# A change to a kernel

A Trainium2 kernel in raw Bass. Each change is traced through the code before it is run; then its result is given, and at the end why.

## The inputs

From the reference program:

~~~python
D_MODEL = 1024
BATCH = 1
SEQ = 256
DEPTH = 1
CONV_DIM = 1024
CONV_WIDTH = 3
DIFF_HEADS = 8
DIFF_HEAD_DIM = 64
DIFF_V_DIM = 2 * DIFF_HEAD_DIM
Q_BLOCK = 128
N_BUCKETS = 32
MAX_DISTANCE = 128
MEM_LEN = 256
CROSS_HEADS = 4
CROSS_HEAD_DIM = D_MODEL // CROSS_HEADS
PEER_HEADS = 8
N_KEYS = 128
N_EXPERTS = N_KEYS * N_KEYS
PEER_TOPK = 16
PEER_DK = 256
PEER_DK_HALF = PEER_DK // 2
PEER_CHUNK = 128
IN_SPLITS = [CONV_DIM, CONV_DIM, CONV_DIM,
             DIFF_HEADS * 2 * DIFF_HEAD_DIM,
             DIFF_HEADS * 2 * DIFF_HEAD_DIM,
             DIFF_HEADS * DIFF_V_DIM,
             D_MODEL, D_MODEL]
IN_COLS = sum(IN_SPLITS)
DEPTH_2 = 2
N_A = DEPTH_2 // 2
N_B = DEPTH_2 - N_A
HEAD_DIM = 64
MIX_WIDTH = D_MODEL
MEM_HEADS = 4
MEM_WIDTH = MEM_HEADS * HEAD_DIM
MAIN_WIDTH = MIX_WIDTH - MEM_WIDTH
POOL_WINDOWS = (2, 4, 8, 16)
POOL_GROUPS = len(POOL_WINDOWS)
POOL_GROUP_DIM = MAIN_WIDTH // POOL_GROUPS
SWA_Q_HEADS = MAIN_WIDTH // HEAD_DIM
WINDOW = 128
def setup_inputs(seed=0):
    out = dict(first_inputs(seed))
    for name, value in second_inputs(seed + 1).items():
        if name != "x":
            out[name + "_2"] = value
    return out
def setup_inputs(seed=0):
    import zlib
    import numpy as np
    out = dict(_drawn_inputs(seed))
    spreads = {}
    factors = {'lambda_q1': 5.273,
     'lambda_k2': 8.0,
     'subln_g': 6.29,
     'norm_cross_g': 8.0,
     'norm_mem_g': 8.0,
     'norm_ffn_g': 8.0,
     'w_pq': 3.941,
     'sub_keys': 3.964,
     'peer_u': 4.354,
     'peer_v': 3.938,
     'norm_mix_2': 4.254,
     'pool_scale_2': 4.228,
     'kv_norm_2': 8.0,
     'k_norm_2': 8.0,
     'q_norm_2': 23.104,
     'mem_norm_2': 8.0,
     'mem_q_norm_2': 8.0,
     'mem_k_norm_2': 8.0,
     'sinks_2': 64.0,
     'norm_mlp_2': 5.459}
    for name, (base, spread) in spreads.items():
        noise = np.random.default_rng([zlib.crc32(name.encode()), seed]).standard_normal(out[name].shape)
        drawn = base * np.exp(spread * noise) if base else spread * noise
        out[name] = __import__('jax').numpy.asarray(drawn.astype(out[name].dtype))
    for name, factor in factors.items():
        out[name] = (out[name] * factor).astype(out[name].dtype)
    return out
~~~

## The kernel

This version passes the check below. Parts that the changes do not touch are left out, as marked.

~~~python
import math
from contextlib import ExitStack
import numpy as np
import concourse.bass as bass
from concourse import mybir
F32 = mybir.dt.float32
F32R = mybir.dt.float32r
I32 = mybir.dt.int32
U32 = mybir.dt.uint32
ALU = mybir.AluOpType
ACT = mybir.ActivationFunctionType
AX = mybir.AxisListType
P = 128
D = 1024
S = 256
KC = D // P
TB = S // P
CW = 512
HEADS = 8
HD = 64
# ... lines 21 to 26 left out
PAIRS = PH * TOPK
# ... lines 28 to 30 left out
POOL_WINDOWS = (2, 4, 8, 16)
# ... lines 32 to 53 left out
CHUNKS = (["q", "q", "k", "k", "v", "v", "cx", "cx", "cc", "cc", "cb", "cb", "gc", "gc", "ga", "ga"]
          + ["ck", "ck", "cv", "cv", "cout", "cout", "aout", "aout", "mixo", "mixo"]
          + ["cq", "cq", "co", "co", "pq", "pq", "pq", "pq"]
          + ["mkva", "mkvb", "ina", "ina", "outa", "outa"] + ["upa"] * 8 + ["downa"] * 8
          + ["kvb", "inb", "inb", "outb", "outb"] + ["upb"] * 8 + ["downb"] * 8)
NCHUNK = len(CHUNKS)
NHALF = 2 * NCHUNK
WIDE = ("v", "cv", "mixo", "co", "outa", "outb", "downa", "downb")
MEMORY = ("mkva", "mkvb")
PAIRED = ("q", "k", "cx", "ck", "cq", "upa", "upb")
# ... lines 64 to 69 stand in the diff
SPARE = 2 * CHUNKS.index("pq") % RAW
def ring():
    first, later = 2 * CHUNKS.index("pq"), 2 * CHUNKS.index("ina")
    slot, turn, before = [], [], []
# ... lines 74 to 86 left out
ROOT_LATER = ("cross", "ffn", "mlpa", "mixb", "mlpb")
ROOTED = [n for n in FIRST_CHUNK if n not in ROOT_LATER]
# ... lines 89 to 94 left out
def plan():
    lin, last, misc, early = {}, {}, {}, {}
    lin_uses, misc_uses = [0] * 4, [0] * 4
    def place(where, uses, key, bank=None):
        bank = len(where) % 4 if bank is None else bank
        where[key] = 4 * uses[bank] + bank
        uses[bank] += 1
# ... lines 102 to 136 left out
    def m(*name):
        place(misc, misc_uses, name, len(misc) % 2 if name[0] == "sc" else None)
# ... lines 139 to 145 left out
        for key in between:
# ... lines 147 to 173 left out
    for h in range(PH):
        m("sc", h)
    for l in "ab":
        for j in range(4):
# ... lines 178 to 184 stand in the diff
    norm("mlpa")
    norm("mixb")
    m("kr")
    for j in range(2):
# ... lines 189 to 192 left out
    return lin, last, misc, early
def build(nc, x_in, mem_in, mem2_in, wstream, experts, vecs_in, bc_in, final_g, rel_in, keys_in, pool_in,
          consts_in, onehot_in, cnt_in, scratch, out):
    LIN, LAST, MISC, EARLY = plan()
    ctx = ExitStack()
    with ctx:
# ... lines 199 to 201 left out
        def sem(name):
            sems[name] = ctx.enter_context(nc.semaphore(name))
            return sems[name]
# ... lines 205 to 210 left out
        op_hi, op_lo = op[:, 0], op[:, 1]
# ... lines 212 to 218 left out
        ident = consts[:, 0:P]
        mean128 = consts[:, P:2 * P]
        mean64 = consts[:, 2 * P:3 * P]
        iota16 = consts[:, 3 * P:3 * P + TOPK]
        def part(at, *shape):
            n = int(np.prod(shape))
            v = arena[:, at:at + n]
            if len(shape) == 2:
                v = v.rearrange("p (a b) -> p a b", a=shape[0])
            if len(shape) == 3:
                v = v.rearrange("p (a b c) -> p a b c", a=shape[0], b=shape[1])
            if len(shape) == 4:
                v = v.rearrange("p (a b c d) -> p a b c d", a=shape[0], b=shape[1], c=shape[2])
            return v
        prob = part(18432, 4, TB, S)
        prob_t = part(20480, 2, 2 * S)
        root_diag = part(18432, TB, P)
# ... lines 236 to 243 left out
        bias = part(14336, HEADS, S)
# ... lines 245 to 252 left out
        junk = part(16384, KC, S)
# ... lines 254 to 256 left out
        keys = raw[:, SPARE, :, :].rearrange("p a (b k) -> p (a b) k", b=2)
        rows = part(0, GSLOTS, 2 * D)
        score = part(16384, TB, 2 * PH, NKEYS)
        staged = [part(at, 2, S) for at in 2 * [19456, 19968] + 2 * [16384, 16896]]
# ... lines 261 to 266 stand in the diff
        raw2 = part(13568, KC, S)
        q_swa = part(0, 2, KC, S)
        k_swa = part(4096, 2, S)
        sqk = part(13568, 4, S)
# ... lines 271 to 273 left out
        query_root = part(17664, 4, 8)
# ... lines 275 to 278 left out
        gfin = part(16384, D)
        x_gained = part(17408, D)
# ... lines 281 to 312 left out
        small = sb("small", [P, 16])
# ... lines 314 to 319 left out
        norm_hi = sem("norm_hi")
        norm_lo = sem("norm_lo")
# ... lines 322 to 325 left out
        half_done = sem("half_done")
        first_block_done = sem("first_block_done")
        lin_free = [sem(f"lin_free{i}") for i in range(4)]
        misc_full = sem("misc_full")
        misc_free = [sem(f"misc_free{i}") for i in range(4)]
# ... lines 331 to 341 left out
        scores_ready = sem("scores_ready")
        gfin_in = sem("gfin_in")
        pool_in_s = sem("pool_in_s")
        alibi_in = sem("alibi_in")
# ... lines 346 to 351 stand in the diff
        v_zeros = sem("v_zeros")
        query_gains = sem("query_gains")
        out_s = sem("out_s")
        dve_chain = sem("dve_chain")
# ... lines 356 to 361 left out
        root_ready = sem("root_ready")
# ... lines 363 to 389 left out
        acc_used = sem("acc_used")
# ... lines 391 to 398 left out
        def lin_bank(key):
            return banks[LIN[key] % 4]
        def misc_bank(key):
            return banks[4 + MISC[key] % 4]
        def wait_lin(eng, key):
            if key in EARLY:
                eng.wait_ge(first_block_done, EARLY[key])
            else:
                eng.wait_ge(half_done, LAST[key])
        def wait_misc(eng, key):
            eng.wait_ge(misc_full, MISC_ORDER[key] + 1)
        def empty_lin(ins, key):
            ins.then_inc(lin_free[LIN[key] % 4], 1)
        def empty_misc(ins, key):
            ins.then_inc(misc_free[MISC[key] % 4], 1)
        def lin_emptied(eng, key):
            eng.wait_ge(lin_free[LIN[key] % 4], LIN[key] // 4 + 1)
        def misc_emptied(eng, key):
            eng.wait_ge(misc_free[MISC[key] % 4], MISC[key] // 4 + 1)
        def gain(name):
            a, n = VEC[name]
            return vecs[:, a:a + n]
        NORMS = ["mix", "mem", "mem2", "cross", "ffn", "final", "mixa", "mlpa", "mixb", "mlpb"]
        def stats(n):
            st = stat[:, NORMS.index(n) % 2, :]
            return st[:, 0:4].rearrange("p (t j) -> p t j", t=TB), st[:, 8:10], st[:, 10:12], st[:, 12:14]
# ... lines 425 to 431 left out
        def norm_pairs(n, k=0):
            return 4 * OPERANDS.index((n, k))
# ... lines 434 to 437 left out
        n_units = n_items = 0
        for kind, items, group in (("diff", HEADS, 2), ("cross", CROSS_HEADS, 1), ("mema", MEM_HEADS, 1),
                                   ("swa", SWA_HEADS, 1), ("memb", MEM_HEADS, 1)):
# ... lines 441 to 447 stand in the diff
            ins.then_inc(ready, 1)
        def point(eng, name):
            eng.wait_ge(ready, POINTS.index(name) + 1)
# ... lines 451 to 460 left out
        def _(sp):
            def load(n):
# ... lines 463 to 469 left out
                sp.dma_start(r, wstream[STREAM[n]].rearrange("p (a b) -> p a b", a=KC)).then_inc(landed, 16)
# ... lines 471 to 495 left out
        def _(pool):
            pool.memset(small[:, 14:16], -0.5).then_inc(pool_chain, 1)
            pool.wait_ge(pool_chain, 1)
            def rstd(n, tb=None):
# ... lines 500 to 503 left out
                pool.tensor_tensor(rs[:, c], ms[:, c], small[:, 14:16][:, c], ALU.pow).then_inc(rstd_s, 1)
# ... lines 505 to 528 left out
            for t in (3, 4):
# ... lines 530 to 532 left out
                for level in range(last + 1):
                    dst, src, back = sums[level + 1], sums[level], POOL_WINDOWS[level] // 2
                    pool.tensor_copy(dst[:, t, 0:back], src[:, t, 0:back])
                    step(pool.tensor_tensor(dst[:, t, back:S], src[:, t, back:S], src[:, t, 0:S - back], ALU.add))
                for lo, hi, group in window_parts(t):
                    ins = pool.tensor_tensor(w0[lo:hi, t, :], sums[group + 1][lo:hi, t, :], cnt[lo:hi, t, :], ALU.mult)
# ... lines 539 to 556 left out
        def _(act):
# ... lines 558 to 563 left out
            def high_parts(upto):
                for n in range(halves[0], min(upto, NHALF)):
                    act.wait_ge(raw_in[SLOT[n]], 16 * (TURN[n] + 1))
                    if n >= HI:
                        act.wait_ge(half_done, n - HI + 1)
                    act.activation(w_hi[:, n % HI, :, :], raw[:, SLOT[n], :, :], ACT.Copy).then_inc(hi_ready, 1)
                halves[0] = max(halves[0], upto)
            def product(key):
                high_parts(LAST[key] + 2)
                wait_lin(act, key)
# ... lines 574 to 580 left out
            def high_rows(n, gain_, buf, k=0, tiles=range(4)):
                for j in tiles:
# ... lines 583 to 585 left out
                    for f in range(2):
                        t = 2 * j + f
                        e = act.activation(op_hi[:, buf, t, :], misc_bank(("xT", n, j))[:, f * S:(f + 1) * S], ACT.Copy,
                                           scale=gain(gain_)[:, t:t + 1])
                    e.then_inc(norm_hi, 1)
            def squares_and_rows(n, weight, buf, gain_=None):
                def square(c, tb):
                    lin_emptied(act, (weight, 2 * c + tb))
                    act.activation(junk[:, 4 * tb + 2 * c:4 * tb + 2 * c + 2, :],
                                   x[:, tb, c * CW:(c + 1) * CW].rearrange("p (a b) -> p a b", a=2), ACT.Square,
                                   accum_out=stats(n)[0][:, tb, c:c + 1]).then_inc(squares, 1)
# ... lines 597 to 607 left out
            def exps(kind, u):
# ... lines 609 to 618 left out
                for qb in range(TB):
                    n = seen_keys(kind, qb)
                    scale = {}
                    if kind == "cross":
                        scale = dict(scale=roots_of("cross")[:, qb:qb + 1])
                    if kind in ("mema", "swa", "memb"):
                        scale = dict(scale=query_inv.rearrange("p a b -> p (a b)")[:, query_at(kind, u, qb)])
                    e = act.activation(prob[:, r, qb, 0:n], src[:, qb, 0:n], ACT.Exp, **scale,
                                       bias=nmax[:, r, qb:qb + 1], accum_out=ssum[:, r, qb:qb + 1])
# ... lines 628 to 644 left out
            def attention(kind, items, group, lag, fill=(), between=None, after=None, begun=False):
# ... lines 646 to 651 left out
                for i in range(items):
# ... lines 653 to 660 left out
                    elif after:
                        free_prob(kind, i + lag, group)
                        exps(after, i + lag - items)
                    if i < len(fill) and fill[i]:
# ... lines 665 to 675 stand in the diff
                e = act.activation(dst, src, ACT.Copy, scale=scale) if scale is not None \
                    else act.activation(dst, src, ACT.Copy)
                empty_lin(e, key)
            sum_squares("mix", x, lambda tb: act.wait_ge(x_in_s[tb], 16))
            high_parts(1)
            act.wait_ge(vecs_in_s, 16)
            high_rows("mix", "mix", 0)
            point(act, "zeros")
            for j in range(4):
# ... lines 685 to 688 left out
                chain(act, act.activation(q_half[0:HD, 0, 2 * j:2 * j + 2, :], src[0:HD], ACT.Copy,
                                          scale=HD ** -0.5), act_chain)
                act.activation(q_half[HD:P, 1, 2 * j:2 * j + 2, :], src[HD:P], ACT.Copy, scale=HD ** -0.5)\
                   .then_inc(queries_ready, 1)
            act.wait_ge(squares, squares_of("mix"))
# ... lines 694 to 722 left out
            act.activation(small[:, 2:4], small[:, 0:2], ACT.Exp).then_inc(lam_exps, 1)
# ... lines 724 to 733 left out
            def gate_sigmoid(name, dst):
                for j in range(4):
                    lin_emptied(act, (name, j))
                act.activation(dst[:, :, :], dst[:, :, :], ACT.Sigmoid).then_inc(gates_ready, 1)
# ... lines 738 to 743 left out
            act.activation(sub_mean, means, ACT.Identity, bias=small[0:HEADS, 8:9]).then_inc(sub_means, 1)
# ... lines 745 to 776 left out
            act.sem_inc(gelu_ready, 1)
# ... lines 778 to 797 left out
            def weigh_rows(k):
                s = k % GSLOTS
                act.wait_ge(dot_ready, k + 2)
                act.activation(gact[:, s:s + 2], dots[:, s:s + 2], ACT.Gelu,
                               scale=stats("ffn")[3][:, k // PAIRS:k // PAIRS + 1]).then_inc(gelu_ready, 1)
                act.wait_ge(gelu_ready, k // 2 + 2)
                act.wait_ge(row_free, k + 2)
                for e in range(2):
                    at = k % PAIRS + e
                    act.activation(wact[:, s + e:s + e + 1], gact[:, s + e:s + e + 1], ACT.Copy,
                                   scale=weight[:, k // PAIRS, at:at + 1]).then_inc(wact_ready, 1)
                act.wait_ge(wact_ready, k + 2)
                for e in range(2):
                    act.activation(diag[:, s + e, :], ident, ACT.Copy, scale=wact[:, s + e:s + e + 1])\
                       .then_inc(diag_ready, 1)
            def square_block(n, tb, src, dst):
                act.activation(dst, src, ACT.Square, accum_out=stats(n)[1][:, tb:tb + 1]).then_inc(squares, 1)
            def high_block(tb, j):
                for f in range(2):
# ... lines 817 to 823 stand in the diff
                wait_misc(act, key)
                if l == 1 and j == 0:
                    act.wait_ge(hf_ready, 2)
                for f in range(2):
                    t = 2 * j + f
                    e = act.activation(mem_hi[l][:, t, :], misc_bank(key)[:, f * S:(f + 1) * S], ACT.Copy,
                                       scale=gain("mem2" + "ab"[l])[:, t:t + 1])
                e.then_inc(norm_hi, 1)
# ... lines 832 to 839 left out
            def root_memory(l):
                key = ("mkr", "ab"[l])
                wait_misc(act, key)
                empty_misc(act.activation(mem_root[:, 2 * l:2 * l + 2, :],
                                          misc_bank(key).rearrange("p (a b) -> p a b", a=2), ACT.Sqrt,
                                          bias=small[:, 9:10]), key)
            def memory_work(k):
# ... lines 847 to 863 left out
                if k == 148:
                    act.wait_ge(norm_lo, norm_pairs("mem2", 1) + 4)
# ... lines 866 to 876 left out
            for n in range(TB * PH):
                for j in range(0, TOPK, 2):
# ... lines 879 to 882 left out
                    if n == TB * PH - 1 and j == 10:
                        act.wait_ge(early_turned, 1)
                        for i in range(4):
                            e = high_block(0, i)
                        e.then_inc(early_hi, 1)
                if n == PH - 1:
                    act.dma_start(gfin, bass.AP(final_g.tensor, 0, [[0, P], [1, D]])).then_inc(gfin_in, 16)
                if n == PH:
                    act.wait_ge(acc_used, 2)
                    square_block("final", 0, x[:, 0, :], x_gained)
# ... lines 893 to 908 stand in the diff
                                          bias=small[:, 9:10]), key)
            def mlp(l):
                wt = "up" + l
                for j in range(16):
                    high_parts(LAST[(wt, 2 * j)] + HI)
                    h = hidden[:, 2 * j:2 * j + 2, :]
                    lin_emptied(act, (wt, 2 * j))
                    lin_emptied(act, (wt, 2 * j + 1))
                    chain(act, act.activation(h, h, ACT.Relu), act_chain)
                    act.activation(h, h, ACT.Square).then_inc(hidden_ready, 1)
            def pool_high(g, j):
                t = 3 * g + j
                wait_misc(act, ("pool", g, j))
                act.activation(op_hi[:, 1, t, :], misc_bank(("pool", g, j))[:, 0:S], ACT.Copy,
                               scale=gain("pool")[:, t:t + 1]).then_inc(pool_hi, 1)
# ... lines 924 to 931 left out
            def query_roots(key, j):
                wait_misc(act, key)
                if key[0] == "qr":
                    by_token(key, j, ACT.Sqrt)
                    return
                empty_misc(act.activation(query_root[:, j, :], misc_bank(key)[:, 0:8], ACT.Sqrt,
                                          bias=small[:, 9:10]), key)
            def by_token(key, j, f):
                act.wait_ge(eps_ready, 1)
                for tb in range(TB):
                    c = slice(4 * tb, 4 * tb + 4)
                    e = act.activation(query_root[:, j, c], misc_bank(key)[:, c], f, bias=small[:, tb:tb + 1])
                empty_misc(e, key)
# ... lines 945 to 956 stand in the diff
            pool_high(0, 1)
            exps("mema", 3)
            high_parts(LAST[("ina", 3)] + 1)
# ... lines 960 to 963 left out
            high_parts(LAST[("ina", 3)] + 2)
# ... lines 965 to 978 left out
            for tb in range(TB):
                for c in range(2):
                    e = act.activation(v_swa[:, tb, :, c, c * HD:(c + 1) * HD], v[:, tb, :, c, :], ACT.Copy,
                                       scale=roots_of("mixb")[:, tb:tb + 1])
            empty_lin(e, ("kvb", 1))
            lin_emptied(act, ("kvb", 0))
            act.activation(sqk[:, 0:2, :], k_swa[:, :, :], ACT.Square).then_inc(head_sq, 1)
# ... lines 986 to 1010 left out
        def _(pe):
            state = {"half": 0, "misc": 0}
            def fill_misc(key):
                assert MISC_ORDER[key] == state["misc"], key
                state["misc"] += 1
                j = MISC[key]
                if j >= 4:
                    pe.wait_ge(misc_free[j % 4], j // 4)
                return misc_bank(key)
            def lin_bank_free(key):
                j = LIN[key]
                if j >= 4:
                    pe.wait_ge(lin_free[j % 4], j // 4)
            def half_chunk(by_feature, src, hi_made=None, lo_made=None, first=True, last=True, between=None,
# ... lines 1025 to 1034 left out
                for ks in (range(4), range(4, KC)) if amid else (range(KC),):
                    if amid and ks[0]:
                        amid()
                    for r in range(2):
                        if r and between:
                            between()
                        for turn, (w, a) in enumerate(((hi, op_hi), (lo, op_hi), (hi, op_lo))):
                            if r == 0 and turn == 1:
                                pe.wait_ge(lo_ready, n + 1)
                            for kc in ks:
# ... lines 1045 to 1053 left out
                                mm = pe.matmul(lin_bank(key)[:, tokens_], l, m, start=start, stop=stop,
                                               skip_group_check=bool(amid) or not (first and last))
# ... lines 1056 to 1085 left out
            def paired_half(src, hi_made=None, lo_made=None, amid=None):
# ... lines 1087 to 1091 left out
                for ks in (range(4), range(4, KC)) if amid else (range(KC),):
# ... lines 1093 to 1095 left out
                    for r in range(2):
# ... lines 1097 to 1103 left out
                        for kc in ks:
                            if r == 0 and hi_made:
                                hi_made(kc)
                                pe.matmul(high, hi[:, kc, f], op_hi[:, src, kc, :], start=(kc == 0), stop=False,
                                          skip_group_check=True)
# ... lines 1109 to 1355 left out
            pe.wait_ge(raw_in[SPARE], 16 * SLOT[:2 * CHUNKS.index("pq")].count(SPARE) + 16)
            scores_of_keys(0)
            pe.sem_inc(row_free, GSLOTS)
# ... lines 1359 to 1362 left out
            def turn_block(tb, src):
                mms = []
                for j in range(4):
                    for f in range(2):
                        at = (2 * j + f) * P
                        mm = pe.matmul(misc_bank(("xT", "mixa", j))[:, f * S + tb * P:f * S + (tb + 1) * P],
                                       src[:, at:at + P], root_diag[:, tb, :], start=True, stop=True,
                                       skip_group_check=True)
                    mms.append(mm)
                return mms
            def memory_turns(l):
                for j in range(4):
# ... lines 1375 to 1377 left out
                    if j == 0 and l == 0:
                        pe.wait_ge(raw_in[SPARE], 16 * SLOT[:2 * CHUNKS.index("pq")].count(SPARE) + 32)
                        pe.wait_ge(root_ready, TB * ROOTED.index("mem2") + TB)
                    for tb in range(TB):
# ... lines 1382 to 1385 left out
                        if tb == TB - 1:
                            mm.then_inc(misc_full, 1)
# ... lines 1388 to 1392 left out
            def memory_means(l):
# ... lines 1394 to 1396 left out
                pe.matmul(b, mean64, mem_sq[:, 2 * l:2 * l + 2, :], start=True, stop=True).then_inc(misc_full, 1)
# ... lines 1398 to 1424 left out
            for tb in range(TB):
                sums = row_sums[tb]
                for k in range(tb * PAIRS, (tb + 1) * PAIRS):
                    s = k % GSLOTS
                    at = k % PAIRS
                    pe.wait_ge(diag_ready, k + 1)
                    for n in range(2):
                        mm = pe.matmul(sums[:, n, :], diag[:, s, :], rows[:, s, D + n * CW:D + (n + 1) * CW],
                                       start=(at == 0), stop=(at == PAIRS - 1), skip_group_check=True)
# ... lines 1434 to 1439 stand in the diff
                            fill_misc(("xT", "mixa", j))
                        pe.wait_ge(root_ready, TB * ROOTED.index("mixa") + 1)
                        turn_block(0, x[:, 0, :])[-1].then_inc(early_turned, 1)
            def mlp(l, last_turns, next_norm=None):
# ... lines 1444 to 1446 left out
                for g in range(4):
                    k = dict(first=(g == 0), last=(g == 3))
                    if g == 3 and next_norm:
                        return product_and_norm((g + 1) % 2, "down" + l, next_norm, **split_made(f"hidden{l}{g}"), **k)
# ... lines 1451 to 1461 stand in the diff
                    for f in range(2):
                        at = 4 * tb + 2 * f
                        mm = pe.matmul(b[:, at:at + 2], sq2[:, t0 + f, tb * P:(tb + 1) * P], mean64[:, 0:P:HD],
# ... lines 1465 to 1470 stand in the diff
            half_chunk(True, 0, between=query_means_a)
            half_chunk(True, 0)
            def pool_block(g, j):
                if g == 0 and j == 0:
                    point(pe, "pool0")
# ... lines 1476 to 1485 left out
                mm.then_inc(misc_full, 1)
# ... lines 1487 to 1530 left out
            for c in range(2):
                for tb in range(TB):
                    at = c * S + tb * P
                    mm = pe.matmul(b[:, at:at + P], mean128, root_diag[:, tb, :], start=False, stop=True,
                                   skip_group_check=True)
            mm.then_inc(misc_full, 1)
# ... lines 1537 to 1563 left out
        def _(dve):
            def do(ins):
                chain(dve, ins, dve_chain)
# ... lines 1567 to 1572 left out
            def low_parts(upto):
                for n in range(halves[0], min(upto, NHALF)):
                    dve.wait_ge(hi_ready, n + 1)
                    if n >= LO:
                        dve.wait_ge(half_done, n - LO + 1)
                    dve.tensor_tensor(w_lo[:, n % LO, :, :], raw[:, SLOT[n], :, :],
                                      w_hi[:, n % HI, :, :].bitcast(F32), ALU.subtract).then_inc(lo_ready, 1)
                halves[0] = max(halves[0], upto)
            def product(key):
                low_parts(LAST[key] + 1)
                wait_lin(dve, key)
# ... lines 1584 to 1590 left out
            def rows2(ap):
                return ap.rearrange("p (a b) -> p a b", a=2)
# ... lines 1593 to 1600 left out
            def low_row(n, gain_, buf, j, k=0, last=True):
                dve.wait_ge(norm_hi, norm_pairs(n, k) + j + 1)
                for f in range(2):
                    t = 2 * j + f
                    ins = dve.scalar_tensor_tensor(op_lo[:, buf, t, :], misc_bank(("xT", n, j))[:, f * S:(f + 1) * S],
# ... lines 1606 to 1610 left out
                    dve.sem_inc(misc_free[MISC["xT", n, j] % 4], 1)
# ... lines 1612 to 1627 left out
            def add_piece(weight, j, times=None):
# ... lines 1629 to 1632 left out
                if times is None:
                    ins = dve.tensor_tensor(xs, lin_bank(key), xs, ALU.add)
                else:
                    ins = dve.scalar_tensor_tensor(xs, lin_bank(key), times[:, tb:tb + 1], xs, ALU.mult, ALU.add)
# ... lines 1637 to 1652 left out
            def maxima(kind, u, bias_ap=None, sink=None):
# ... lines 1654 to 1658 left out
                if bias_ap is not None:
                    for qb in range(TB):
                        n = seen_keys(kind, qb)
                        ins = dve.tensor_tensor(prob[:, r, qb, 0:n], b[:, qb, 0:n], bias_ap[:, S - n:S], ALU.add)
# ... lines 1663 to 1671 left out
                if kind == "cross":
                    do(ins)
                    ins = dve.tensor_tensor(nmax[:, r, :], nmax[:, r, :], stats("cross")[3], ALU.mult)
# ... lines 1675 to 1782 left out
            empty_misc(dve.tensor_copy(bias_row, misc_bank(("bias",))[0:8, 0:BIAS_ROW]), ("bias",))
# ... lines 1784 to 1947 left out
            def add_rows(tb):
                dve.wait_ge(row_free, GSLOTS + (tb + 1) * PAIRS)
                for n in range(2):
                    xs = x[:, tb, n * CW:(n + 1) * CW]
                    dve.tensor_tensor(xs, row_sums[tb][:, n, :], xs, ALU.add).then_inc(acc_used, 1)
            def memory_low(l, j):
                key = ("xT", "mem2" + "ab"[l], j)
                dve.wait_ge(norm_hi, norm_pairs("mem2", l) + j + 1)
                if j == 0:
                    dve.wait_ge(hf_ready, 2) if l == 0 else dve.wait_ge(half_done, LAST[("mkva", 1)])
                for f in range(2):
                    t = 2 * j + f
                    ins = dve.scalar_tensor_tensor(mem_lo[l][:, t, :], misc_bank(key)[:, f * S:(f + 1) * S],
                                                   gain("mem2" + "ab"[l])[:, t:t + 1], mem_hi[l][:, t, :].bitcast(F32),
                                                   ALU.mult, ALU.subtract)
                ins.then_inc(norm_lo, 1)
                dve.wait_ge(norm_lo, norm_pairs("mem2", l) + j + 1)
                dve.sem_inc(misc_free[MISC[key] % 4], 1)
# ... lines 1966 to 1971 left out
            def memory_work(k):
# ... lines 1973 to 1977 left out
                if k == 84:
                    low_parts(LAST[("mkva", 1)])
                if k in (89, 91, 93, 95):
                    memory_low(0, (k - 89) // 2)
                if k == 120:
                    low_parts(LAST[("mkvb", 0)])
                if k == 132:
                    low_parts(LAST[("mkvb", 1)])
                if k in (135, 137, 139, 141):
# ... lines 1987 to 1992 stand in the diff
            for h in range(AHEAD):
                dve.wait_ge(scores_ready, h + 1)
                top_experts(0, h)
                low_parts(LAST[("pq", 2 + h)])
            for n in range(TB * PH):
# ... lines 1998 to 2018 left out
                if n == PH + 3:
                    dve.wait_ge(gfin_in, 16)
                    dve.wait_ge(rstd_s, roots_before(("final", 0)) + 1)
                    at_point(dve.scalar_tensor_tensor(x[:, 0, :], x[:, 0, :], stats("final")[3][:, 0:1], gfin,
                                                      ALU.mult, ALU.mult), "h0")
                if n == PH + 4:
                    mean_of_block("mixa", 0, 2)
                if n == PH + 6:
                    dve.wait_ge(rstd_s, roots_before(("mixa", 0)) + 1)
                    dve.tensor_scalar(root_diag[:, 0, :], ident, stats("mixa")[3][:, 0:1], None, ALU.mult)\
                       .then_inc(root_ready, 1)
            def low_block(tb, j):
                for f in range(2):
# ... lines 2032 to 2038 stand in the diff
            for j in range(4):
# ... lines 2040 to 2052 stand in the diff
            mean_of_block("mixa", 1, 4)
            dve.wait_ge(rstd_s, roots_before(("mixa", 1)) + 1)
# ... lines 2055 to 2069 stand in the diff
                do(dve.tensor_copy(dst[:, t:t + 1, 0:back], src[:, t:t + 1, 0:back]))
                do(dve.tensor_tensor(dst[:, t:t + 1, back:S], src[:, t:t + 1, back:S], src[:, t:t + 1, 0:S - back],
                                     ALU.add))
            def windows(t, point_=None):
                last = (t * P + P - 1) // POOL_GROUP
                sums = u_pool, w0, w1, w0, w1
# ... lines 2076 to 2079 left out
                ins = dve.tensor_tensor(w0[:, t, :], w0[:, t, :], u_pool[:, t, :], ALU.subtract)
                at_point(ins, point_) if point_ else do(ins)
            def pool_low(g, j):
                t, key = 3 * g + j, ("pool", g, j)
                dve.wait_ge(pool_hi, t + 1)
                empty_misc(dve.scalar_tensor_tensor(op_lo[:, 1, t, :], misc_bank(key)[:, 0:S],
                                                    gain("pool")[:, t:t + 1],
                                                    op_hi[:, 1, t, :].bitcast(F32), ALU.mult, ALU.subtract), key)
            def query_inverses(key, j):
                misc_emptied(dve, key)
                do(dve.reciprocal(query_inv[:, j, :], query_root[:, j, :]))
# ... lines 2091 to 2101 stand in the diff
                    lo = HD * (h % 2)
                    return lo, lo + HD, 1, t0 + h // 2, S
                return f
            def take_memory_head(h):
                take("mema", h, half_tile(SWA_TILES))
# ... lines 2107 to 2112 stand in the diff
            pool_low(0, 0)
            pool_low(0, 1)
            low_parts(LAST[("ina", 3)] + 1)
            normalise("mema", 2)
            take_memory_head(0)
            normalise("mema", 3)
# ... lines 2119 to 2125 stand in the diff
            take_memory_head(3)
            pool_low(1, 1)
            pool_low(1, 2)
            def mlp(l):
                rs = add_and_take("out" + l, "mlp" + l, "mlp" + l, 0)
                do(dve.tensor_tensor(stats("mlp" + l)[1], rs, rs, ALU.mult))
                up_done = LAST[("up" + l, 31)]
                for g in range(4):
                    if g < 2:
                        sum_tiles("up" + l, range(6) if g == 0 else range(6, 16), hidden)
                    dve.wait_ge(hidden_ready, 16 * "ab".index(l) + 4 * (g + 1))
# ... lines 2137 to 2146 left out
            dve.memset(v_swa[:, :, :, 1, 0:HD], 0.0).then_inc(v_zeros, 1)
# ... lines 2148 to 2150 left out
            dve.tensor_scalar(small[:, 0:TB], stats("mixb")[2], 1e-6, None, ALU.mult).then_inc(eps_ready, 1)
# ... lines 2152 to 2156 left out
            dve.tensor_scalar(small[:, 11:12], gain("mqnb"), HD ** -0.5, None, ALU.mult).then_inc(query_gains, 1)
# ... lines 2158 to 2208 left out
    columns = {"mix": tiles(i["norm_mix_g"][0]), "cross": tiles(i["norm_cross_g"][0]),
               "mem": tiles(i["norm_mem_g"][0]), "ffn": tiles(i["norm_ffn_g"][0]),
               "mixa": tiles(i["norm_mix_2"][0]), "mixb": tiles(i["norm_mix_2"][1]),
               "mlpa": tiles(i["norm_mlp_2"][0]), "mlpb": tiles(i["norm_mlp_2"][1]), "kv": tiles(i["kv_norm_2"]),
               "mem2a": tiles(i["mem_norm_2"][0]), "mem2b": tiles(i["mem_norm_2"][1]),
               "conv": tiles(i["conv_w"][0]), "subln": i["subln_g"][0].reshape(P, 1),
# ... lines 2215 to 2262 left out
~~~

## The check

Each version is built for the chip and then run in the instruction-level simulator with its race detector on. The run must end, and the outputs must be finite and agree with the reference within bounds. A version can fail by a data race, a semaphore race, a deadlock, NaN or inf, wrong values, a read of memory that it has not written, or a refusal by the build. The simulator fills memory that was never written with NaN and refuses most reads of bytes that still belong to an earlier tile.

## Change 1, to the kernel above

~~~diff
--- before.py
+++ after.py
@@ -64,6 +64,7 @@
 FIRST_CHUNK = {"mix": CHUNKS.index("q"), "mem": CHUNKS.index("ck"), "cross": CHUNKS.index("cq"),
                "ffn": CHUNKS.index("pq"), "mem2": CHUNKS.index("mkva"), "mixa": CHUNKS.index("ina"),
                "mlpa": CHUNKS.index("upa"), "mixb": CHUNKS.index("kvb"), "mlpb": CHUNKS.index("upb")}
+MIXA_GAIN = ("mixa", "mix")
 STREAM = list(range(NHALF))
 _at = 2 * CHUNKS.index("ina")
 STREAM[_at:_at + 4] = [_at + 3, _at, _at + 1, _at + 2]
@@ -178,7 +179,9 @@
             place(misc, misc_uses, ("xT", "mem2" + l, j), j % 2)
     for i, l in enumerate("ab"):
         place(misc, misc_uses, ("mkr", l), i)
+    place(misc, misc_uses, ("gf",), 2)
     norm("mixa")
+    m("rho")
     m("mqr", "a")
     for name in MIXER_A:
         m(*name)
@@ -261,6 +264,7 @@
         u_pool = part(0, SWA_TILES, S)
         win = part(2048, 2, SWA_TILES, S)
         cnt = part(5120, SWA_TILES, S)
+        root_row = part(11520, P)
         pool_w = part(6656, 2 * len(POOL_BLOCKS), P)
         mq_half = part(8448, 2, 2, S)
         sq2 = part(11520, KC, S)
@@ -346,6 +350,7 @@
         slope_diags = sem("slope_diags")
         late_windows = sem("late_windows")
         memory_roots = sem("memory_roots")
+        inputs_taken = sem("inputs_taken")
         eps_ready = sem("eps_ready")
         key_eps = sem("key_eps")
         swa_out = sem("swa_out")
@@ -441,7 +446,7 @@
             UNIT0[kind], ITEM0[kind] = n_units, n_items
             n_units += items * group
             n_items += items
-        POINTS = ["zeros", "kmem_a", "kmem_b", "h0", "xg", "mq", "pool0", "pool5", "k_swa"]
+        POINTS = ["zeros", "kmem_a", "kmem_b", "h0", "gains", "xg", "mq", "rho", "pool0", "pool5", "k_swa"]
         def at_point(ins, name):
             assert POINTS[count.setdefault("point", 0)] == name, name
             count["point"] += 1
@@ -665,11 +670,8 @@
                         fill[i]()
                     if kind in ("diff", "mema"):
                         turned(kind, i)
-            def copy_lin(key, dst, scale=None, ahead=True):
-                if ahead:
-                    product(key)
-                else:
-                    wait_lin(act, key)
+            def copy_lin(key, dst, scale=None):
+                product(key)
                 src = lin_bank(key)
                 if len(dst.shape) == 3:
                     src = src.rearrange("p (a b) -> p a b", a=2)
@@ -817,7 +819,7 @@
                     t = 2 * j + f
                     e = act.activation(op_hi[:, 0, t, tb * P:(tb + 1) * P],
                                        misc_bank(("xT", "mixa", j))[:, f * S + tb * P:f * S + (tb + 1) * P], ACT.Copy,
-                                       scale=gain("mixa")[:, t:t + 1])
+                                       scale=gain(MIXA_GAIN[tb])[:, t:t + 1])
                 return e
             def memory_high(l, j):
                 key = ("xT", "mem2" + "ab"[l], j)
@@ -893,16 +895,17 @@
                 if n == PH + 3:
                     point(act, "h0")
                     square_block("mixa", 0, x[:, 0, :], x_gained)
+            point(act, "gains")
+            for j in range(4):
+                wait_misc(act, ("xT", "mixa", j))
+                high_block(1, j).then_inc(norm_hi, 1)
             act.wait_ge(acc_used, 4)
             square_block("final", 1, x[:, 1, :], xn[:, 0, :])
+            high_parts(LAST[("ina", 1)])
             point(act, "xg")
             square_block("mixa", 1, x_gained, xn[:, 1, :])
             act.dma_start(pool_w, pool_in.rearrange("p (a b) -> p a b", b=P)).then_inc(pool_in_s, 16)
             act.dma_start(cnt[:, :, :], cnt_in.rearrange("p (a b) -> p a b", a=SWA_TILES)).then_inc(pool_in_s, 16)
-            for j in range(4):
-                wait_misc(act, ("xT", "mixa", j))
-                high_block(1, j).then_inc(norm_hi, 1)
-            high_parts(LAST[("ina", 1)])
             def roots(key, dst):
                 wait_misc(act, key)
                 empty_misc(act.activation(dst, misc_bank(key).rearrange("p (a b) -> p a b", a=2), ACT.Sqrt,
@@ -945,12 +948,25 @@
             point(act, "mq")
             take_queries(("ina", 0), slice(6, 8), mq_half, small[:, 10:11])
             high_parts(LAST[("ina", 0)] + 2)
-            query_roots(("mqr", "a"), 0)
-            copy_lin(("ina", 1), u_pool[:, 0:2, :])
-            copy_lin(("ina", 2), u_pool[:, 2:4, :])
+            wait_misc(act, ("rho",))
+            empty_misc(act.activation(root_row, misc_bank(("rho",))[:, 0:P], ACT.Copy, scale=float(P)), ("rho",))
+            key = ("mqr", "a")
+            wait_misc(act, key)
+            point(act, "rho")
+            act.activation(query_root[:, 0, 0:4], misc_bank(key)[:, 0:4], ACT.Sqrt, bias=small[:, 9:10])
+            empty_misc(act.activation(query_root[:, 0, 4:8], misc_bank(key)[:, 4:8], ACT.Sqrt, bias=small[:, 13:14]),
+                       key)
+            def take_inputs(i):
+                wait_lin(act, ("ina", i))
+                src = lin_bank(("ina", i)).rearrange("p (a b) -> p a b", a=2)
+                act.activation(u_pool[:, 2 * i - 2:2 * i, 0:P], src[:, :, 0:P], ACT.Copy).then_inc(inputs_taken, 1)
+            high_parts(LAST[("ina", 1)] + 2)
+            take_inputs(1)
+            high_parts(LAST[("ina", 2)] + 2)
+            take_inputs(2)
             exps("mema", 0)
             exps("mema", 1)
-            copy_lin(("ina", 3), u_pool[:, 4:6, :], ahead=False)
+            take_inputs(3)
             exps("mema", 2)
             turned("mema", 0)
             pool_high(0, 0)
@@ -1434,6 +1450,13 @@
                     mm.then_inc(row_free, 1)
                     if k == 5 * TOPK - 2:
                         token_rows_of(1)
+                    if k == 200:
+                        pe.wait_ge(gfin_in, 16)
+                        b = fill_misc(("gf",))
+                        for t in range(KC):
+                            mm = pe.matmul(b[:, 2 * t:2 * t + 2], gfin[:, t * P:(t + 1) * P], ident[:, 0:2],
+                                           start=True, stop=True, skip_group_check=True)
+                        mm.then_inc(misc_full, 1)
                     memory_work(k)
                     if k == TB * PAIRS - 8:
                         for j in range(4):
@@ -1451,11 +1474,14 @@
                     tokens((g + 1) % 2, **split_made(f"hidden{l}{g}"), **k)
                     tokens((g + 1) % 2, **k)
             pe.wait_ge(early_lo, 1)
-            point(pe, "xg")
-            pe.wait_ge(root_ready, TB * ROOTED.index("mixa") + 2)
-            for mm in turn_block(1, x_gained):
-                mm.then_inc(misc_full, 1)
-            pe.wait_ge(acc_used, 4)
+            for c in range(2):
+                pe.wait_ge(acc_used, 3 + c)
+                for j in (2 * c, 2 * c + 1):
+                    for f in range(2):
+                        at = (2 * j + f) * P
+                        mm = pe.transpose(misc_bank(("xT", "mixa", j))[:, f * S + P:(f + 1) * S], x[:, 1, at:at + P],
+                                          ident)
+                    mm.then_inc(misc_full, 1)
             def query_means(key, t0):
                 b = fill_misc(key)
                 for tb in range(TB):
@@ -1465,6 +1491,9 @@
                                        start=True, stop=True, skip_group_check=True)
                 mm.then_inc(misc_full, 1)
             def query_means_a():
+                pe.wait_ge(root_ready, TB * ROOTED.index("mixa") + 2)
+                b = fill_misc(("rho",))
+                pe.matmul(b[:, 0:P], mean128, root_diag[:, 1, :], start=True, stop=True).then_inc(misc_full, 1)
                 pe.wait_ge(head_sq, 3)
                 query_means(("mqr", "a"), 6)
             half_chunk(True, 0, **normed("mixa"))
@@ -1987,6 +2016,12 @@
                     memory_low(1, (k - 135) // 2)
                 if k in (184, 186):
                     norm_memory((k - 184) // 2)
+                if k == 206:
+                    wait_misc(dve, ("gf",))
+                    at_point(dve.tensor_tensor(gain("mix"), misc_bank(("gf",))[:, 0:2 * KC:2], gain("mixa"), ALU.mult),
+                             "gains")
+                    point(dve, "gains")
+                    dve.sem_inc(misc_free[MISC["gf",] % 4], 1)
                 if k == 224:
                     low_parts(LAST[("mkvb", 1)] + 1)
             low_parts(LAST[("pq", 1)])
@@ -2032,7 +2067,7 @@
                     t, c = 2 * j + f, slice(tb * P, (tb + 1) * P)
                     ins = dve.scalar_tensor_tensor(op_lo[:, 0, t, c],
                                                    misc_bank(("xT", "mixa", j))[:, f * S + tb * P:f * S + (tb + 1) * P],
-                                                   gain("mixa")[:, t:t + 1], op_hi[:, 0, t, c].bitcast(F32),
+                                                   gain(MIXA_GAIN[tb])[:, t:t + 1], op_hi[:, 0, t, c].bitcast(F32),
                                                    ALU.mult, ALU.subtract)
                 return ins
             dve.wait_ge(early_hi, 1)
@@ -2040,13 +2075,22 @@
                 ins = low_block(0, j)
             ins.then_inc(early_lo, 1)
             add_rows(1)
+            for j in range(4):
+                dve.wait_ge(norm_hi, norm_pairs("mixa") + j + 1)
+                low_block(1, j).then_inc(norm_lo, 1)
+                dve.wait_ge(norm_lo, norm_pairs("mixa") + j + 1)
+                dve.sem_inc(misc_free[MISC["xT", "mixa", j] % 4], 1)
             dve.wait_ge(gfin_in, 16)
             dve.wait_ge(acc_used, 4)
             at_point(dve.tensor_tensor(x_gained, x[:, 1, :], gfin, ALU.mult), "xg")
             mean_of_block("final", 1, 3)
             final_root, mixa_root = stats("final")[3][:, 1:2], stats("mixa")[3][:, 1:2]
+            do(dve.memset(mq_half[HD:P, 0, :, :], 0.0))
+            do(dve.memset(mq_half[0:HD, 1, :, :], 0.0))
+            at_point(dve.tensor_scalar(small[:, 10:11], gain("mqna"), HD ** -0.5, None, ALU.mult), "mq")
             dve.wait_ge(rstd_s, roots_before(("final", 1)) + 1)
             do(dve.tensor_tensor(small[:, 12:13], final_root, final_root, ALU.mult))
+            low_parts(LAST[("ina", 1)])
             dve.wait_ge(squares, squares_of("ffn") + 4)
             ss = stats("mixa")[1][:, 1:2]
             do(dve.tensor_tensor(ss, ss, small[:, 12:13], ALU.mult))
@@ -2055,15 +2099,16 @@
             dve.tensor_scalar(root_diag[:, 1, :], ident, mixa_root, final_root, ALU.mult, ALU.mult)\
                .then_inc(root_ready, 1)
             do(dve.tensor_scalar(x[:, 1, :], x_gained, final_root, None, ALU.mult))
-            for j in range(4):
-                dve.wait_ge(norm_hi, norm_pairs("mixa") + j + 1)
-                low_block(1, j).then_inc(norm_lo, 1)
-                dve.wait_ge(norm_lo, norm_pairs("mixa") + j + 1)
-                dve.sem_inc(misc_free[MISC["xT", "mixa", j] % 4], 1)
-            low_parts(LAST[("ina", 1)])
-            do(dve.memset(mq_half[HD:P, 0, :, :], 0.0))
-            do(dve.memset(mq_half[0:HD, 1, :, :], 0.0))
-            at_point(dve.tensor_scalar(small[:, 10:11], gain("mqna"), HD ** -0.5, None, ALU.mult), "mq")
+            at_point(dve.tensor_scalar(small[:, 13:14], stats("mixa")[2][:, 1:2], stats("final")[2][:, 1:2], 1e-6,
+                                       ALU.mult, ALU.mult), "rho")
+            def root_inputs(i):
+                key = ("ina", i)
+                wait_lin(dve, key)
+                misc_emptied(dve, ("rho",))
+                do(dve.tensor_tensor(u_pool[:, 2 * i - 2:2 * i, P:S], rows2(lin_bank(key))[:, :, P:S],
+                                     root_row.unsqueeze(1).broadcast_to([P, 2, P]), ALU.mult))
+                dve.wait_ge(inputs_taken, i)
+                dve.sem_inc(lin_free[LIN[key] % 4], 1)
             dve.wait_ge(pool_in_s, 32)
             w0, w1 = win[:, 0], win[:, 1]
             def window(dst, src, t, back):
@@ -2091,11 +2136,11 @@
                 do(dve.tensor_scalar(query_neg[:, j, :], query_inv[:, j, :], -1.0, None, ALU.mult))
             low_parts(LAST[("ina", 1)] + 1)
             query_inverses(("mqr", "a"), 0)
-            lin_emptied(dve, ("ina", 1))
+            root_inputs(1)
             windows(0)
             windows(1)
             low_parts(LAST[("ina", 2)] + 1)
-            lin_emptied(dve, ("ina", 2))
+            root_inputs(2)
             windows(2, "pool0")
             def half_tile(t0):
                 def f(h):
@@ -2107,6 +2152,7 @@
             maxima("mema", 0)
             maxima("mema", 1)
             normalise("mema", 0)
+            root_inputs(3)
             maxima("mema", 2)
             normalise("mema", 1)
             maxima("mema", 3)
@@ -2119,7 +2165,6 @@
             pool_low(0, 2)
             take_memory_head(1)
             pool_low(1, 0)
-            lin_emptied(dve, ("ina", 3))
             windows(SWA_TILES - 1, "pool5")
             low_parts(LAST[("ina", 3)] + 2)
             take_memory_head(2)
~~~

### Trace

**Step 1, inventory in diff order.**
- `MIXA_GAIN` picks a gain per token block.
- `plan` adds `("gf",)` on misc bank 2 and `("rho",)`, shifting later misc banks.
- `root_row = part(11520, P)` is new.
- Semaphore `inputs_taken` is new, and `POINTS` gains "gains" and "rho".
- `copy_lin` loses `ahead`.
- `high_block` and `low_block` take `gain(MIXA_GAIN[tb])`.
- On ACT, the block 1 high parts move ahead of `square_block("final", 1, ...)`, and `high_parts` moves up.
- ACT copies rho, takes roots with two biases, and copies only columns 0:P of each `ina` half.
- PE adds the `gf` matmuls at k == 200, plain transposes of `x[:, 1]`, and the `rho` matmul.
- DVE forms `gain("mix")` at k == 206, moves the low blocks and memsets, computes `small[:, 13:14]`, and `root_inputs(i)` scales columns P:S.

**Step 2, points.** Could the build assertion in `at_point` fire? DVE emits h0 at n = 11. It emits gains at k = 206, which lies in n = 12 (192 to 207). Then come xg, mq, rho and pool0. The new list has the same order, so the assertion holds.

**Step 3, `gf`.** `pe.matmul(b[:, 2 * t:2 * t + 2], gfin[:, t * P:(t + 1) * P], ident[:, 0:2], ...)` puts g[128t + m] in column 2t of partition m. For t = 0, 3 and 7 the columns are 0, 6 and 14, and `[:, 0:2 * KC:2]` reads those 8. DVE multiplies them by `gain("mixa")`, with one PSUM input. The old contents of `gain("mix")` were last needed by the first norm, whose ACT reads precede `norm_hi`. ACT reads the new value after `point(act, "gains")`; DVE waits on the same point before freeing bank 2.

**Step 4, can k = 200 and k = 206 block each other?** PE at 200 needs `diag_ready` 201, from `weigh_rows(200)`, which needs `dot_ready` 202. By its k = 206 DVE should have passed those dots, though the loop's inner lines are left out. The DMA for `gfin_in` was issued at n = PH - 1. If bank 2 once held block 0's row sums, ACT's `act.wait_ge(acc_used, 2)` at n = PH precedes the diagonals for k = 200. No cycle appears.

**Step 5, block 1 transposes.** PE waits for `early_lo`, so the engines have finished block 0 in those banks. For c = 0 it waits for `acc_used` 3 and transposes columns 0 to 511 (j = 0, 1). For c = 1 it waits for 4 and takes the rest. `mm.then_inc(misc_full, 1)` sits in the j loop, giving four increments. The transpose writes only columns f*S + P onward. The Trainium skill's PSUM page says clearing bits leaves data alone, and nothing here accumulates. DVE overwrites `x[:, 1, :]` only after `norm_hi` for j = 3, hence after every transpose.

**Step 6, do the moved `high_parts` and `low_parts` make a cycle?** ACT issues the final squares before `high_parts(LAST[("ina", 1)])`, so DVE's mean and root can proceed. DVE's `low_parts` then follows ACT's high parts. PE's first `ina` half needs `norm_hi`, `norm_lo` and these parts, not `rho`. Its `root_ready` wait comes later, in `query_means_a`. No engine waits backwards.

**Step 7, arithmetic.** Block 1 now lacks its token factor ρ = mixa_root * final_root. Pool inputs get it through `root_row`: `mean128` over the diagonal gives ρ/128 if its entries are 1/128, as its name and the `scale=float(P)` imply. For queries, mean(q²)/ρ² needs eps/ρ². `small[:, 13:14]` is the product of the two mean columns and 1e-6, which matches. Columns 4:8 of `mqr` are tb = 1 with tokens on partitions, so the bias lands properly.

**Step 8, `root_row` bytes.** It covers 11520 to 11647, which lies in `sq2` tile 0. `query_means(("mqr", "a"), 6)` reads tiles 6 and 7, from 13056 upward. The PE read of `root_diag` (18432) precedes ACT's wait for `rho`, and `exps("mema", 0)` over that region comes after it. DVE reads `root_row` after `misc_emptied(dve, ("rho",))`. These reads are ordered.

**Step 9, `u_pool` readers.** ACT writes columns 0:128, DVE 128:256. For i = 1, DVE chains its write, waits for `inputs_taken` 1, and increments `lin_free`. For i = 2 and 3 the waits are 2 and 3. `windows(0)` and `windows(1)` follow both writes. The pool engine's wait before t = 3, 4 is left out; if it is on `lin_free`, it still covers both halves.

**Step 10, the source bank of those two copies.** Are the two PSUM reads ordered? ACT runs `wait_lin(act, ("ina", i))` and reads `src[:, :, 0:P]`. DVE runs `wait_lin(dve, key)`, then `misc_emptied(dve, ("rho",))`, and reads `rows2(lin_bank(key))[:, :, P:S]`. Both operands lie in one 2 KiB bank, on all 128 partitions, hence the same four quadrants.

For i = 1, `empty_misc(..., key)` on `mqr` releases DVE's `query_inverses`. ACT continues with `high_parts` and `take_inputs(1)` while DVE continues with `root_inputs(1)`. Both then wait on the same `half_done` value and can start together. `dve.wait_ge(inputs_taken, i)` stands after the DVE read, so it orders the release of the bank, not the reads. For i = 2 the pattern repeats, though DVE's windows may delay it. For i = 3 ACT reads after exps 1 and DVE after `normalise("mema", 0)`, again unordered.

The PSUM page states that ScalarE read against VectorE read on one bank and quadrant is a collision, disjoint columns included. No printed line separates them. By contrast, `low_block` waits on `norm_hi` and `pool_low` on `pool_hi` before sharing a bank.

**Step 11, remaining places.** Moved memsets of `mq_half` follow `add_rows(1)`, whose `row_free` wait covers all expert rows. `take_inputs(3)` precedes exps 2 on ACT, and DVE's `normalise("mema", 0)` needs only exps 0, so no deadlock shows. Any other users of `small[:, 13]` would be in left-out lines.

**Step 12, weighing.** The values, counts and lifetimes trace cleanly. The one unclosed place is the pair of simultaneous reads of the `ina` bank in `take_inputs` and `root_inputs`: a PSUM bank conflict, first possible at i = 1. Both are reads of disjoint columns, so a detector that looks only at bytes would let them by, which leaves real doubt. The forecast is a bank conflict.

Verdict before the run: it fails with a data race (chance of passing: 46 in 100).

### Result

The version failed with a data race.

~~~text
PsumBankConflict: PSUM bank conflict (core 0): DVE READ(banks0) and the earlier Activation READ(banks0) both use PSUM bank 1, partitions 0-31, and nothing orders them: the earlier instruction is Activation instruction #948 and engine DVE is only synchronized with Activation instructions through #946.
Prior Instruction I-3334 : ACT Activation wait:S[half_done]>=74 out=[dt.float32@arena_set:[[21508, 128], [256, 2], [1, 128]]] in=[dt.float32@banks0_set+512:[[1024, 128], [256, 2], [1, 128]], 0, 1, 0] func=ActivationFunctionType.Copy  update:S[inputs_taken]++1
Current Instruction I-14143 : DVE TensorTensor wait:S[misc_free1]>=28 out=[dt.float32@arena_set+128:[[21508, 128], [256, 2], [1, 128]]] in=[dt.float32@banks0_set+640:[[1024, 128], [256, 2], [1, 128]], dt.float32@arena_set+11520:[[21508, 128], [0, 2], [1, 128]]] op=AluOpType.mult  update:S[dve_chain]++1
~~~

## Trying a fix

Step 10 found it: Activation I-3334 is `take_inputs(1)`, reading bank 1 from element 512; DVE I-14143 is `root_inputs(1)`, reading it from 640. DVE must wait for `inputs_taken` before its read, for every `i`; the existing wait stands one line too late.

~~~diff
--- before.py
+++ after.py
@@ -2106,7 +2106,7 @@
                 wait_lin(dve, key)
                 misc_emptied(dve, ("rho",))
+                dve.wait_ge(inputs_taken, i)
                 do(dve.tensor_tensor(u_pool[:, 2 * i - 2:2 * i, P:S], rows2(lin_bank(key))[:, :, P:S],
                                      root_row.unsqueeze(1).broadcast_to([P, 2, P]), ALU.mult))
-                dve.wait_ge(inputs_taken, i)
                 dve.sem_inc(lin_free[LIN[key] % 4], 1)
             dve.wait_ge(pool_in_s, 32)
~~~

`inputs_taken` rises with each completed ACT copy, so count `i` places the DVE read after the ACT read in all three banks. DVE already waited for this count before releasing the bank, and nothing it did in between feeds ACT, so no new cycle arises. `do` still precedes the `lin_free` increment. What remains is a second fault hidden behind this one, in any left-out users of `u_pool`, `small[:, 13:14]` or the bytes of `root_row`. Chance of passing: 85 in 100.

The patched version passed the check.

The run confirms that with the `inputs_taken` wait in front of the `tensor_tensor` the check finds no conflict; the patched version was not run on a chip. The patch cures the fault for i = 1, 2 and 3. It gives up the overlap of the two engines' reads of one bank, which was the conflict itself. The split between ACT and DVE stays, and no printed line shows another place to mend.

## Why change 1 failed

The deciding rule is the PSUM page's in the Trainium skill: ScalarE and VectorE reads of one bank and quadrant at the same time collide, disjoint columns included. Before the change `copy_lin` on ACT alone emptied the banks of `("ina", 1)` to `("ina", 3)`, and `lin_emptied` held DVE's windows behind it. The page measured wrong data and status 1004 for such reads, so the same is to be expected on a chip if the two overlap (not run there).

The trace in hindsight. The forecast of a bank conflict was right, and step 10 decided it. Its column ranges and its `inputs_taken` values 1, 2 and 3 hold on a recount. The result settles the doubt in step 12 about a detector that looks only at bytes: this one goes by bank and partitions, reads included. Only the first pair was reported; the patched version orders i = 2 and i = 3 by the same wait. Steps 4, 9 and 11 rested partly on left-out lines, and step 7 on the name `mean128`.

To carry over. When a change splits the evacuation of one PSUM bank between ACT and DVE and both touch the same 32-partition quadrant, check that a wait on the first engine's read stands before the second engine's read, since disjoint columns do not keep two reads apart.
